# A change to a kernel

A Trainium2 kernel in Tile. Each change is traced through the code before it is run; then its result is given, and at the end why.

## The inputs

From the reference program:

~~~python
D_MODEL = 1024
BATCH = 1
SEQ = 4096
DEPTH = 2
DEC_BATCH = 8
DEC_SEQ = 16
PAST_LEN = 2048
CHUNK = 64
N_A_LAYERS = DEPTH // 2
N_B_LAYERS = DEPTH - N_A_LAYERS
D_RNN = D_MODEL
N_RG_BLOCKS = 4
RG_BLOCK = D_RNN // N_RG_BLOCKS
CONV_WIDTH = 4
RG_C = 8.0
N_HEADS = 16
HEAD_DIM = 64
N_KV_HEADS = 2
GROUP = N_HEADS // N_KV_HEADS
WINDOW = 128
WIN_CHUNKS = WINDOW // CHUNK
EPS = 1e-6
kernel_name = "yoco_rglru_swa_sink_stream_step"
_drawn_inputs = setup_inputs
def setup_inputs(seed: int = 0) -> dict:
    key = jax.random.key(seed)
    ks = iter(jax.random.split(key, 32))
    nrm = lambda shape, scale: jax.random.normal(next(ks), shape, jnp.float32) * scale
    f32 = jnp.float32
    kv_len = min(WINDOW, PAST_LEN)
    u = jax.random.uniform(next(ks), (N_A_LAYERS, D_RNN), f32, 0.9, 0.999)
    a_base = u ** (1.0 / RG_C)
    a_lambda = jnp.log(a_base) - jnp.log1p(-a_base)
    return {
        "x_prompt": nrm((BATCH, SEQ, D_MODEL), 1.0),
        "x_sample": nrm((DEC_BATCH, DEC_SEQ, D_MODEL), 1.0),
        "cache_k": nrm((DEC_BATCH, kv_len, N_KV_HEADS, HEAD_DIM), 1.0),
        "cache_v": nrm((DEC_BATCH, kv_len, N_KV_HEADS, HEAD_DIM), 1.0),
        "state_conv": nrm((N_A_LAYERS, DEC_BATCH, CONV_WIDTH - 1, D_RNN), 1.0),
        "state_rglru": nrm((N_A_LAYERS, DEC_BATCH, D_RNN), 0.5),
        "a_norm": 1.0 + nrm((N_A_LAYERS, D_MODEL), 0.02),
        "a_w_in": nrm((N_A_LAYERS, D_MODEL, 2 * D_RNN), D_MODEL ** -0.5),
        "a_conv_w": nrm((N_A_LAYERS, CONV_WIDTH, D_RNN), CONV_WIDTH ** -0.5),
        "a_conv_b": nrm((N_A_LAYERS, D_RNN), 0.02),
        "a_gate_a_w": nrm((N_A_LAYERS, N_RG_BLOCKS, RG_BLOCK, RG_BLOCK), RG_BLOCK ** -0.5),
        "a_gate_a_b": nrm((N_A_LAYERS, D_RNN), 0.02),
        "a_gate_x_w": nrm((N_A_LAYERS, N_RG_BLOCKS, RG_BLOCK, RG_BLOCK), RG_BLOCK ** -0.5),
        "a_gate_x_b": nrm((N_A_LAYERS, D_RNN), 0.02),
        "a_lambda": a_lambda,
        "a_w_out": nrm((N_A_LAYERS, D_RNN, D_MODEL), D_RNN ** -0.5),
        "kv_norm": 1.0 + nrm((D_MODEL,), 0.02),
        "w_kv": nrm((D_MODEL, 2 * N_KV_HEADS * HEAD_DIM), D_MODEL ** -0.5),
        "k_norm": 1.0 + nrm((HEAD_DIM,), 0.02),
        "b_norm": 1.0 + nrm((N_B_LAYERS, D_MODEL), 0.02),
        "b_w_in": nrm((N_B_LAYERS, D_MODEL, 2 * N_HEADS * HEAD_DIM), D_MODEL ** -0.5),
        "q_norm": 1.0 + nrm((N_B_LAYERS, HEAD_DIM), 0.02),
        "sinks": nrm((N_B_LAYERS, N_HEADS), 0.5),
        "b_w_out": nrm((N_B_LAYERS, N_HEADS * HEAD_DIM, D_MODEL), (N_HEADS * HEAD_DIM) ** -0.5),
    }
def setup_inputs(seed=0):
    import zlib
    import numpy as np
    out = dict(_drawn_inputs(seed))
    spreads = {}
    factors = {'a_norm': 2.806,
     'a_gate_a_b': 8.0,
     'a_gate_x_b': 7.769,
     'kv_norm': 2.813,
     'k_norm': 2.894,
     'b_norm': 8.0,
     'q_norm': 8.0,
     'sinks': 34.256}
    for name, (base, spread) in spreads.items():
        noise = np.random.default_rng([zlib.crc32(name.encode()), seed]).standard_normal(out[name].shape)
        drawn = base * np.exp(spread * noise) if base else spread * noise
        out[name] = __import__('jax').numpy.asarray(drawn.astype(out[name].dtype))
    for name, factor in factors.items():
        out[name] = (out[name] * factor).astype(out[name].dtype)
    return out
~~~

## The kernel

This version passes the check below. Parts that the changes do not touch are left out, as marked.

~~~python
from contextlib import ExitStack
import concourse.bass as bass
import concourse.tile as tile
from concourse import mybir
# ... lines 5 to 10 stand in the diff
AF = mybir.ActivationFunctionType
OP = mybir.AluOpType
AX = mybir.AxisListType.X
PSUM = bass.MemoryType.PSUM
DRAM = bass.MemoryType.DRAM
P = 128
KT = 8
NB = 256
NS = 128
EPS = 1e-6
XS = 64.0
V_AN, V_CW, V_CB, V_BA, V_BX, V_LAM, V_KN, V_BN, V_QN = 0, 1, 5, 6, 7, 8, 9, 10, 11
OGS = 2.0 ** -38
# ... lines 24 to 28 left out
def after(e, i):
# ... lines 30 to 45 left out
        nc.vector.tensor_scalar(x, v, scale, eps, op0=OP.mult, op1=OP.add)
    else:
        nc.vector.scalar_tensor_tensor(x, v, scale, eps, op0=OP.mult, op1=OP.add)
# ... lines 49 to 51 left out
    for _ in range(3):
# ... lines 53 to 58 left out
    e.nc.vector.tensor_tensor_reduce(mx, mx, fac, scale=1.0, scalar=2.0 ** -100, op0=OP.mult, op1=OP.max, accum_out=m1)
    return m1
def absmax_all(e, m1, tag):
    nc = e.nc
    ps = e.ps_s.tile([P, 512], F32, name="pss")[:, :P]
    nc.tensor.matmul(ps, m1.to_broadcast([P, P]), e.ident, start=True, stop=True)
    m2 = e.sm.tile([P, 1], F32, name="m2" + tag)
    nc.vector.tensor_reduce(m2, ps, axis=AX, op=OP.max)
    return m2
def inv_scale(e, m1, up, tag):
    nc = e.nc
    m = absmax_all(e, m1, tag)
    nc.vector.tensor_scalar(m.bitcast(U32), m.bitcast(U32), 0x7F800000, None, op0=OP.bitwise_and)
    s = e.sm.tile([P, 1], F32, name="is" + tag)
# ... lines 73 to 80 stand in the diff
        self.raw = [w[:, k + 2] for k in range(n_in)]
        for h in range(0, n_in, 3):
            g = min(h + 3, n_in)
            e.load(w[:, h + 2:g + 2], src[:, h:g])
        self.src = src[:, n_in:]
        self.mx = e.sm.tile([P, len(ranges)], F32, name=f"mx{len(ranges)}", bufs=2 if len(ranges) < 8 else 3)
        self.largest(range(n_in))
# ... lines 88 to 96 stand in the diff
            for k, t in enumerate(ends):
                self.e.load(t, self.src[:, k])
        else:
            self.e.load(ends, self.src)
            ends = [ends[:, k] for k in range(2)]
        n = len(self.raw)
        self.raw += ends
# ... lines 104 to 106 left out
        self.fac = fac
        self.m1 = absmax_rows(self.e, self.mx, facabs, "w")
        return self
    def finish(self):
        e, nc, w = self.e, self.e.nc, self.w
        wid = w.shape[2]
        s_, si = e.col(), e.col()
# ... lines 114 to 119 left out
        for i, (k, c0, c1) in enumerate(self.ranges[self.pool:], self.pool):
            r = self.raw[k][:, c0:c1]
            nc.gpsimd.tensor_tensor(r, r, gs[:, i:i + 1].to_broadcast([P, c1 - c0]), op=OP.mult)
        for i, (k, c0, c1) in enumerate(self.ranges):
            f, r = w[:, k].bitcast(F16), self.raw[k][:, c0:c1]
            hi, lo = f[:, c0:c1], f[:, wid + c0:wid + c1]
            if i < self.pool:
                nc.scalar.activation(hi, r, AF.Copy, scale=gs[:, i:i + 1])
                self.ready = nc.vector.scalar_tensor_tensor(lo, r, gs[:, i:i + 1], hi, op0=OP.mult, op1=OP.subtract)
            else:
                nc.scalar.activation(hi, r, AF.Copy)
                nc.gpsimd.tensor_tensor(lo, r, hi, op=OP.subtract)
        return s_, si
# ... lines 133 to 141 stand in the diff
    for st in range(n // P):
        for i, q in enumerate(sq):
            nc.tensor.matmul(ss_ps[:, st:st + 1], q[:, st * P:(st + 1) * P], e.ones, start=i == 0, stop=i == len(sq) - 1)
def add_squares(e, acc, x, n):
    nc = e.nc
    q = e.tmp.tile([P, 2, NB], F32, name="sq" if acc is not None else e.t_acc, bufs=2 if acc is not None else e.b_acc)[:, :, :n]
# ... lines 148 to 152 left out
def fold(e, acc, n, one=None):
    if one is None:
        one = e.tmp.tile([P, NB], F32, name=e.t_one, bufs=e.b_one)[:, :n]
# ... lines 156 to 164 left out
    ps = e.ps_s.tile([P, 512], F32, name="pss")
# ... lines 166 to 169 left out
    ps = e.ps_s.tile([P, 512], F32, name="pss")
    for st in range(n // P):
        nc.tensor.matmul(ps[:, st * P:(st + 1) * P], r[:, st:st + 1].to_broadcast([P, P]), e.ident, start=True, stop=True)
    sb = e.tmp.tile([P, NB], F32, name="Rb", bufs=1)[:, :n]
    nc.scalar.activation(sb, ps[:, :n], AF.Copy)
    return sb
def normed(e, xts, R, n):
    nc = e.nc
    out = []
    for x in xts:
        t = e.tmp.tile([P, 2, NB], F32, name="sq")[:, :, :n]
        nc.gpsimd.tensor_tensor(t, x, R.unsqueeze(1).to_broadcast([P, 2, n]), op=OP.mult)
        hl = e.tmp.tile([P, 2, 2, NB], F16, name="xn", bufs=e.n_xn)
# ... lines 183 to 186 left out
def mm3(e, ps, w, x, ks):
    nc = e.nc
    for i, k in enumerate(ks):
        for j, (a, b) in enumerate(PASSES):
            nc.tensor.matmul(ps, w(k, a), x(k, b), start=(i == 0 and j == 0), stop=(i == len(ks) - 1 and j == 2))
        if i % (2 if ps.shape[-1] > NB else 4) == (1 if ps.shape[-1] > NB else 3):
            yield
def run(gen):
    for _ in gen:
        pass
def weave(gens, sides):
    i = 0
    for f in sides.get(0, ()):
        f()
    for g in gens:
        for _ in g:
            i += 1
            for f in sides.get(i, ()):
                f()
    return i
# ... lines 207 to 213 left out
def a_weights_head(e):
# ... lines 215 to 220 left out
    nc.scalar.activation(t, t, AF.Exp, scale=-1.0)
# ... lines 222 to 238 left out
    e.vabs = e.keep.tile([P, 12, KT], F32, name="vabs")
# ... lines 240 to 259 left out
        setattr(e, nm, e.keep.tile([P, w, KT], F32, name=nm))
    e.gW = [e.wp.tile([P, 2, 2, 512], F32, name=f"w4{h}") for h in "ab"]
# ... lines 262 to 272 stand in the diff
    v = e.vec
    w = e.prep[p][0]
    s, si = w.finish()
    e.wA.append(w.w)
    js = slice(2 * p, 2 * p + 2)
# ... lines 278 to 282 left out
    sg = e.col()
    nc.vector.tensor_scalar(sg, us, 0.5, None, op0=OP.mult)
# ... lines 285 to 287 left out
    ub, fac = work[:, 14:15], work[:, 16:20]
# ... lines 289 to 310 left out
def a_pair_gates(e, p):
    nc = e.nc
    _, gi = e.prep[p][1].finish()
    sga = e.col()
    nc.vector.tensor_scalar(sga, gi, 0.5, None, op0=OP.mult)
    e.sga.append(sga)
def a_out_load(e):
    ends = e.big.tile([P, 4, 512], F32, name="hghl")
    e.wO = [prep_slot(e, 5 + o, e.ins["a_w_out"][o], e.one8, e.one8, ends[:, 2 * o:2 * o + 2]) for o in range(2)]
def a_out_finish(e):
    e.soi = [w.finish()[1] for w in e.wO]
    e.wO = [w.w for w in e.wO]
class BlockA:
    def __init__(self, e, bi):
        self.e, self.bi = e, bi
        self.sample = bi < 0
        self.n = NS if self.sample else NB
        self.st = {}
        self.acc = self.half = None
        self.src = e.ins["xs"] if self.sample else e.ins["xp"][bi]
    def load_x(self, p):
        e = self.e
        t = e.tmp.tile([P, 2, NB], F32, name="xt", bufs=e.n_xt)[:, :, :self.n]
        e.load(t, self.src[:, 2 * p:2 * p + 2, :])
        return t
    def load(self, early=False):
        e, n = self.e, self.n
        if early and self.sample:
            x = e.big.tile([P, KT, NB], F32, name="hg")[:, :, :n]
            self.x = [x[:, 2 * p:2 * p + 2] for p in range(4)]
            for h in range(2):
                e.load(x[:, 4 * h:4 * h + 4], self.src[:, 4 * h:4 * h + 4])
        else:
            self.x = [self.load_x(p) for p in range(4)]
        if not early:
            self.sq = sum_squares(e, self.x, n)
# ... lines 347 to 352 left out
        ps = [e.ps_g.tile([P, 512], F32, name="pg") for _ in range(n // P)]
        for p in range(4):
            q = e.tmp.tile([P, 2, NB], F32, name="sq")[:, :, :n]
# ... lines 356 to 371 left out
        self.mx = e.sm.tile([P, 4], F32, name="amax")
    def proj(self, p, half, mid=None):
        e, n = self.e, self.n
        W = e.wA[p]
        ps = e.ps_m.tile([P, 2, NB], F32, name="pm")[:, :, :n]
# ... lines 377 to 386 left out
            hg = [e.tmp.tile([P, 2, NB], F32, name="xt", bufs=e.n_xt).rearrange("p a (b c) -> p (a b) c", b=2) for _ in range(2)]
# ... lines 388 to 420 left out
        self.st[p] = [xc, xhl]
# ... lines 422 to 425 left out
        nc.scalar.activation(v, pg, AF.Tanh, scale=e.sgate[p])
# ... lines 427 to 434 left out
        for w_, ps in enumerate((pr, pi)):
# ... lines 436 to 476 left out
    def split(self):
        e, n, nc = self.e, self.n, self.e.nc
        s, si = dyn_scale(e, self.mx, "h")
        if self.sample:
            h = [e.tmp.tile([P, 2, 2, NB], F16, name="xn", bufs=e.n_xn).rearrange("p a b c -> p a (b c)") for _ in range(2)]
            h = [t.rearrange("p a (k n) -> p a k n", k=4) for t in h]
            self.hl = [[h[k // 4][:, x, k % 4] for k in range(KT)] for x in range(2)]
            pair = lambda p, x: h[p // 2][:, x, p % 2 * 2:p % 2 * 2 + 2]
        else:
            h = e.big.tile([P, 2, KT, NB], F16, name="hghl")
            self.hl = [[h[:, x, k] for k in range(KT)] for x in range(2)]
            pair = lambda p, x: h[:, x, 2 * p:2 * p + 2]
        for p in range(4):
            src = self.hg[p]
            hi, lo = (pair(p, x) for x in range(2))
            nc.scalar.activation(hi, src, AF.Copy, scale=s)
            nc.vector.scalar_tensor_tensor(lo, src, s, hi, op0=OP.mult, op1=OP.subtract)
        self.inv = e.sm.tile([P, 2], F32, name="oinv")
        for o in range(2):
            nc.vector.tensor_tensor(self.inv[:, o:o + 1], si, e.soi[o], op=OP.mult)
    def out(self, o):
        e, n, nc, hl = self.e, self.n, self.e.nc, self.hl
        ps = e.ps_m.tile([P, 2, NB], F32, name="pm")[:, :, :n]
        W = e.wO[o // 2]
        for t in range(2):
            c = (o % 2) * 2 + t
            run(mm3(e, ps[:, t], lambda k, a: part(W, k, a, c * P, c * P + P), lambda k, b: hl[b][k],
                range(KT)))
        x = self.load_x(o)
        nc.vector.scalar_tensor_tensor(x, ps, self.inv[:, o // 2:o // 2 + 1], x, op0=OP.mult, op1=OP.add)
        e.store(e.x1[self.bi][:, 2 * o:2 * o + 2, :], x)
        self.acc = add_squares(e, self.acc, x, n)
        if o == 3:
            self.acc = fold(e, self.acc, n)
# ... lines 511 to 518 left out
def layer_a(e):
    bs = BlockA(e, -1)
    blocks = [BlockA(e, i) for i in range(e.nblk)]
    b0 = blocks[0]
# ... lines 523 to 568 left out
    prev = b0
    for i in range(1, e.nblk):
        b = blocks[i]
        nxt = blocks[i + 1] if i + 1 < e.nblk else None
        first, last = i == 1, nxt is None
# ... lines 574 to 629 left out
        prev = b
# ... lines 631 to 644 left out
def cache_load(e):
    nc = e.nc
    mx = e.sm.tile([P, 6], F32, name="mxc", bufs=1)
    for i in range(6):
        t = e.tmp.tile([P, 2, NB], F32, name="sq")
# ... lines 650 to 657 left out
    gqa = e.sm.tile([P, 1], F32, name="gqa", bufs=1)
    nc.scalar.activation(gqa, e.gqc, AF.Abs)
    e.mc = [absmax_rows(e, mx[:, 0:4], gqa.to_broadcast([P, 4]), "c"), absmax_rows(e, mx[:, 4:6], e.one8[:, 0:2], "c")]
def cache_max(e):
    for c, m in zip((e.mk, e.mv), e.mc):
        e.nc.vector.tensor_scalar(c, absmax_all(e, m, "c"), 1.0 / XS, None, op0=OP.mult)
def b_q_load(e, g, ends):
# ... lines 665 to 671 stand in the diff
    nc.vector.tensor_scalar(t, s, XS, None, op0=OP.mult)
    nc.vector.tensor_tensor(t, t, t, op=OP.mult)
    nc.vector.tensor_scalar(t, t, EPS, None, op0=OP.mult)
    nc.vector.tensor_copy(cols, t.to_broadcast(list(cols.shape)))
def b_rest(e, p, ends):
    p.rest(ends).factors(e.vec[:, V_BN], e.vabs[:, V_BN])
def b_q_finish(e, g):
    b_eps(e, e.wQ[g].finish()[0], e.eps[:, 8 * g:8 * g + 8])
    e.wQ[g] = e.wQ[g].w
# ... lines 681 to 689 left out
def b_gate_load(e, g, ends):
# ... lines 691 to 697 stand in the diff
    t = e.col()
    nc.vector.tensor_scalar(t, si, 0.5 / XS, None, op0=OP.mult)
    e.bsg.append(t)
    nc.vector.tensor_scalar(e.rf[:, 4 * g:4 * g + 4], e.one8[:, 0:4], t, None, op0=OP.mult)
    e.wG[g] = e.wG[g].w
def b_out_load(e):
    ends = e.big.tile([P, 4, 512], F32, name="hghl")
    e.wOb = [prep_slot(e, 5 + o, e.ins["b_w_out"][o], e.rf, e.rf, ends[:, 2 * o:2 * o + 2]) for o in range(2)]
def b_out_finish(e):
    nc = e.nc
    for o in range(2):
        _, si = e.wOb[o].finish()
        for x, c in enumerate((e.oc, e.oc_s)):
            nc.vector.tensor_tensor(e.oi[o][x], si, c, op=OP.mult)
            nc.vector.tensor_scalar(e.oi[o][x], e.oi[o][x], 1.0 / OGS, None, op0=OP.mult)
    e.wOb = [w.w for w in e.wOb]
def b_consts(e):
    nc = e.nc
    store = e.wp.tile([P, 2048], F32, name="w4b")
    used = [0]
    def k(shape, nm):
        n, a = 1, used[0]
        for d in shape[1:]:
            n *= d
        used[0] = a + n
        t = store[:, a:a + n]
        return t if len(shape) == 2 else t.rearrange("p (a b) -> p a b", a=shape[1])
# ... lines 725 to 730 left out
    nc.vector.tensor_reduce(fm, f, axis=AX, op=OP.max, apply_absolute_value=True)
# ... lines 732 to 738 left out
        return t, ti
# ... lines 740 to 753 stand in the diff
    nc.vector.tensor_tensor(mk, e.mk, fm, op=OP.max)
    Fs, Fsi = scaled(mk, "Fc")
# ... lines 756 to 761 left out
    nc.vector.tensor_scalar(e.nsfs, e.nsfs, Fsi, None, op0=OP.mult)
# ... lines 763 to 779 left out
    nc.vector.tensor_scalar(e.oc, e.ukv, 4.0, None, op0=OP.mult)
# ... lines 781 to 786 stand in the diff
    e.vs12 = k([P, 1], "vs12")
    nc.vector.memset(e.vs12, 2.0 ** -12)
class BlockB:
    def __init__(self, e, bi, before=None):
# ... lines 791 to 807 stand in the diff
    def norm(self):
        e, n = self.e, self.n
        c = 2 * e.nblk if self.sample else 2 * self.bi
# ... lines 811 to 814 left out
    def kv(self, st):
        e, nc = self.e, self.e.nc
        ps = e.ps_m.tile([P, 512], F32, name="pm")[:, :256]
        x = self.lhs(st)
        yield from mm3(e, ps, lambda k, b: x(k, b), lambda k, a: part(e.wKV, k, a, 0, 256), range(KT))
        kf = e.tmp.tile([P, 2, 64], F32, name="kf")
        nc.scalar.activation(kf, ps[:, 0:128].rearrange("p (h d) -> p h d", d=64), AF.Copy)
        vt = e.tmp.tile([P, 2, 128], F16, name="vt", bufs=4)
        sc = e.vns if self.sample else e.vs12
# ... lines 824 to 836 stand in the diff
            self.ss[st] = self.e.sm.tile([P, 18], F32, name="ss18")
        return self.ss[st]
    def last(self, st):
        return not self.sample and self.bi == self.e.nblk - 1 and st == 1
    def q(self, st, g):
        e, nc = self.e, self.e.nc
        ps = e.ps_m.tile([P, 512], F32, name="pm")
# ... lines 844 to 847 left out
        sq = e.tmp.tile([P, 2, NB], F32, name="sq").rearrange("p a (h d) -> p (a h) d", d=64)
        nc.gpsimd.tensor_tensor(sq, qf, qf, op=OP.mult)
        nc.vector.tensor_reduce(self.sums(st)[:, 8 * g:8 * g + 8], sq, axis=AX, op=OP.add)
        self.qf.append(qf)
        if g and not self.sample:
            self.qk_norm(st)
# ... lines 854 to 860 stand in the diff
            nc.vector.tensor_tensor(self.ko, kf, e.gk.unsqueeze(1).to_broadcast([P, 2, 64]), op=OP.mult)
            dst = e.outs["s_new" if self.sample else "p_kv"]
            e.store(dst[:, 0], self.ko)
# ... lines 864 to 889 stand in the diff
            self.sg = e.big.tile([P, KT, NB], F32, name="hg")
        W = e.wG[p // 2]
        ps = e.ps_m.tile([P, 2, NB], F32, name="pm")[:, :, :n]
        for t in range(2):
            c = (p % 2) * 2 + t
            yield from mm3(e, ps[:, t], lambda k, a: part(W, k, a, c * P, c * P + P), lambda k, b: self.xn[k // 2][:, b, k % 2, :n],
                range(KT))
# ... lines 897 to 910 stand in the diff
            for j2 in (0, 2):
# ... lines 912 to 974 stand in the diff
        rv = e.tmp.tile([P, 2, 256], F32, name="s", bufs=4)
        e.load(rv[:, :, 0:128], e.ins["cache_vT"][:, 2 * j:2 * j + 2])
# ... lines 977 to 984 stand in the diff
            ps = e.ps_a.tile([P, 2, 256], F32, name="pa")
            s2 = e.tmp.tile([P, 2, 256], F32, name="s", bufs=4)[:, :, 0:144]
            negm = e.sm.tile([P, 2], F32, name="negms")
            den = e.sm.tile([P, 2], F32, name="dens")
            for g in range(2):
                ql = self.Q[0, g][:, b].rearrange("p h t -> p (h t)")
                for h in range(2):
                    nc.tensor.matmul(ps[:, g, 0:128], ql, c_[:, x, h, 128 * g:128 * g + 128], start=h == 0, stop=h == 1)
                for h in range(2):
                    nc.tensor.matmul(ps[:, g, 128:144], ql, kT[:, 2 * g + h, 16 * b:16 * b + 16], start=h == 0, stop=h == 1)
            for g in range(2):
                nc.vector.tensor_tensor_reduce(s2[:, g], ps[:, g, 0:144], e.bias_s[:, g], scale=e.nsfs[:, g:g + 1],
                                               scalar=e.nsink_s[:, g:g + 1], op0=OP.add, op1=OP.min,
                                               accum_out=negm[:, g:g + 1])
# ... lines 999 to 1046 stand in the diff
    d = e.sm.tile(w, F32, name=f"d{w[1]}")
    r = e.sm.tile(w, F32, name=f"ri{w[1]}")
    nc.vector.tensor_tensor(d, negm, nsink, op=OP.subtract)
    nc.scalar.activation(d, d, AF.Exp)
    nc.vector.tensor_tensor(d, d, den, op=OP.add)
    nc.vector.tensor_scalar(d, d, 2.0 ** -10, None, op0=OP.mult)
    nc.vector.reciprocal(r, d)
    return r
def layer_b(e, prev, tail):
    e.store(e.outs["s_old"], e.ins["cache_tail"])
    bs = BlockB(e, -1)
# ... lines 1058 to 1065 stand in the diff
    prev.out(2)
    prev.out(3)
    run(bs.q(0, 0))
    b_q_finish(e, 1)
    tail.split()
    run(bs.kv(0))
# ... lines 1072 to 1082 left out
    b0 = BlockB(e, 0)
# ... lines 1084 to 1087 left out
    units = [(0, 0), (0, 1), (1, 0), (1, 1)]
    last, nxt = None, b0
    for i in range(e.nblk + 1):
        b = nxt
        nxt = BlockB(e, i + 1, b) if i + 1 < e.nblk else None
        sides = {}
        at = lambda i, f: sides.setdefault(i, []).append(f)
        def score_at(gen, first, step, n=4):
            for j in range(n):
# ... lines 1097 to 1103 stand in the diff
            value_at(last, (1, 1), 20)
        else:
            sc = [bs.sample_scores(j) for j in range(4)]
# ... lines 1107 to 1121 stand in the diff
        dense = [b.kv(0), b.kv(1)] + [b.q(st, g) for st in range(2) for g in range(2)]
        old = last or bs
        if last is None:
# ... lines 1125 to 1131 stand in the diff
def tile_kernel(ctx, tc, ins, outs):
    nc = tc.nc
    e = Env()
    e.nc, e.tc, e.ins, e.outs = nc, tc, ins, outs
    e.nblk = ins["xp"].shape[0]
    pool = lambda name, bufs, **k: ctx.enter_context(tc.tile_pool(name=name, bufs=bufs, **k))
# ... lines 1138 to 1142 left out
    e.load = lambda o, i: nc.sync.dma_start(o, i)
    e.store = lambda o, i: nc.sync.dma_start(o, i)
    e.cols = e.keep.tile([P, 96], F32, name="cols")
    e.ones = e.col()
    nc.vector.memset(e.ones, 1.0 / 1024)
    e.one8 = e.keep.tile([P, KT], F32, name="one8")
# ... lines 1149 to 1152 left out
    e.vec = e.keep.tile([P, 12, KT], F32, name="vec")
    nc.sync.dma_start(e.vec, ins["vecs"])
    e.r1 = e.keep.tile([P, 2 * e.nblk + 1], F32, name="r1")
    e.x1 = {b: e.dram.tile([P, KT, NB if b >= 0 else NS], F32, name=f"x1_{b}") for b in range(-1, e.nblk)}
    ctx.enter_context(tc.manual_schedule(engines={mybir.EngineType.PE}))
    with ExitStack() as a:
        e.n_xt, e.n_xn, e.xn_lo = 6, 8, nc.vector
        e.t_acc, e.b_acc, e.t_one, e.b_one = "sr", 1, "ssum", 1
        e.tmp = a.enter_context(tc.tile_pool(name="tmpa", bufs=2))
        psum = lambda name, bufs: a.enter_context(tc.tile_pool(name=name, bufs=bufs, space=PSUM))
        e.ps_m, e.ps_g, e.ps_s = psum("psm", 5), psum("psg", 2), psum("pss", 1)
        prev, tail = layer_a(e)
    with ExitStack() as b:
        e.n_xt, e.n_xn, e.xn_lo = 4, 4, nc.gpsimd
        e.t_acc, e.b_acc, e.t_one, e.b_one = "s", 4, "s", 4
        e.tmp = b.enter_context(tc.tile_pool(name="tmpb", bufs=2, reuse_waits="tile"))
        psum = lambda name, bufs: b.enter_context(tc.tile_pool(name=name, bufs=bufs, space=PSUM, reuse_waits="tile"))
        e.ps_m, e.ps_a, e.ps_v, e.ps_s = psum("psm", 3), psum("psa", 2), psum("psv", 2), psum("psb", 1)
        layer_b(e, prev, tail)
def pack(inputs):
# ... lines 1173 to 1185 left out
    vec = [g["a_norm"][0], *g["a_conv_w"][0], g["a_conv_b"][0], g["a_gate_a_b"][0], g["a_gate_x_b"][0],
           g["a_lambda"][0], g["kv_norm"], g["b_norm"][0], np.tile(g["q_norm"][0], 16)]
# ... lines 1188 to 1191 left out
    slot = lambda m: m.reshape(KT, P, 2, 512).transpose(2, 1, 0, 3)
    r["b_q"] = c(slot(bw[:, :1024]))
    perm = np.arange(1024).reshape(2, 8, 64).transpose(1, 0, 2).reshape(-1)
    r["b_gate"] = c(slot(bw[:, 1024:][:, perm]))
    r["b_w_out"] = c(slot(g["b_w_out"][0][perm]))
# ... lines 1197 to 1203 stand in the diff
    r["cache_kT"] = c(np.concatenate([kt, kt], 0))
    r["cache_vT"] = c(cv.transpose(1, 0, 2, 3).reshape(P, 8, 128))
    r["cache_tail"] = c(np.stack([ck[:, 16:], cv[:, 16:]], 0).reshape(2, 8, 112 * 128))
    f = np.float32
# ... lines 1208 to 1220 stand in the diff
def out_shapes(nb):
    return {"yp": (nb, P, KT, NB), "ys": (P, KT, NS), "p_kv": (P, 2, 2, 64), "s_new": (P, 2, 2, 64),
            "s_old": (2, 8, 112 * 128), "p_conv": (P, KT, 3), "p_h": (P, KT), "s_conv": (P, KT, 8, 3), "s_h": (P, KT, 8)}
def unpack(o):
    import numpy as np
    c = np.ascontiguousarray
# ... lines 1227 to 1236 left out
def kernel(**inputs):
# ... lines 1238 to 1241 left out
    ins = {n: nc.dram_tensor(f"in_{n}_dram", a.shape, mybir.dt.from_np(a.dtype), kind="ExternalInput").ap()
           for n, a in packed.items()}
    shapes = out_shapes(packed["xp"].shape[0])
    outs = {n: nc.dram_tensor(f"out_{n}_dram", s, F32, kind="ExternalOutput").ap() for n, s in shapes.items()}
# ... lines 1246 to 1249 left out
~~~

## The check

Each version is built for the chip and then run in the instruction-level simulator with its race detector on. The run must end, and the outputs must be finite and agree with the reference within bounds. A version can fail by a data race, a semaphore race, a deadlock, NaN or inf, wrong values, a read of memory that it has not written, or a refusal by the build. The simulator fills memory that was never written with NaN and refuses most reads of bytes that still belong to an earlier tile. Tile gives a tile its slot at its first write; tiles of one tag take their slots in the order in which the code first writes them, while other ready work may be reordered; a deadlock over slots is found when the kernel is built. The race detector takes semaphore waits and drains, with what follows from them, as order. Queue order serves between TensorE's matmuls and transposes, except in the row-tile case below; on another engine it does not order a compute instruction's write after an earlier compute instruction's read, whatever the distance. It also counts as data races, when nothing orders them, two engines on one PSUM bank and 32-partition quadrant, reads included; two matmuls from different row tiles of one tiling mode into one bank and quadrant; and two Pool instructions in which different Q7 cores both read or both write the same 16 partitions, the cores being counted from each operand's start partition. A wait on an engine's compute instruction covers its earlier compute instructions. Most reads of SBUF or PSUM bytes last written under another tensor's name are refused, padding included.

## Change 1, to the kernel above

~~~diff
--- before.py
+++ after.py
@@ -5,6 +5,7 @@
 from concourse.masks import make_identity
 from concourse._compat import with_exitstack
 F16 = mybir.dt.float16
+BF16 = mybir.dt.bfloat16
 F32 = mybir.dt.float32
 U32 = mybir.dt.uint32
 I32 = mybir.dt.int32
@@ -73,8 +74,9 @@
     nc.vector.tensor_scalar(s.bitcast(I32), m.bitcast(I32), -1.0, float((2 * 127 + 6 + up) << 23), op0=OP.mult, op1=OP.add)
     return s, m
 class Prep:
-    def __init__(self, e, w, src, ranges, ends, pool):
+    def __init__(self, e, w, src, ranges, ends, pool, act=()):
         nc = e.nc
+        self.act = act
         self.e, self.w, self.ranges, self.pool = e, w, ranges, pool
         pieces, wid = w.shape[1:]
         n_in = pieces - 2
@@ -88,9 +90,13 @@
         if ends is not None:
             self.rest(ends)
     def largest(self, pieces):
+        e = self.e
         for i, (k, c0, c1) in enumerate(self.ranges):
-            if k in pieces:
-                self.e.nc.vector.tensor_reduce(self.mx[:, i:i + 1], self.raw[k][:, c0:c1], axis=AX, op=OP.max,
+            if k in pieces and k in self.act:
+                junk = e.tmp.tile([P, 512], BF16, name="junk", bufs=1)[:, :c1 - c0]
+                e.nc.scalar.activation(junk, self.raw[k][:, c0:c1], AF.Abs, accum_out=self.mx[:, i:i + 1])
+            elif k in pieces:
+                e.nc.vector.tensor_reduce(self.mx[:, i:i + 1], self.raw[k][:, c0:c1], axis=AX, op=OP.max,
                                                apply_absolute_value=True)
     def rest(self, ends):
         if isinstance(ends, list):
@@ -133,9 +139,9 @@
 def part(w, k, a, c0, c1):
     n = w.shape[-1]
     return w[:, k].bitcast(F16)[:, a * n + c0:a * n + c1]
-def prep_slot(e, slot, src, fac, facabs, ends, wid=512, pool=6):
+def prep_slot(e, slot, src, fac, facabs, ends, wid=512, pool=6, act=()):
     w = e.wp.tile([P, KT, wid], F32, name=f"w{slot}")
-    p = Prep(e, w, src, [(k, 0, wid) for k in range(KT)], ends, pool)
+    p = Prep(e, w, src, [(k, 0, wid) for k in range(KT)], ends, pool, act)
     return p.factors(fac, facabs) if ends is not None else p
 def col_sums(e, sq, n, ss_ps):
     nc = e.nc
@@ -262,11 +268,11 @@
     e.raw_g, e.raw_in = (e.wp.tile([P, KT, 512], F32, name=f"w{i}") for i in (5, 6))
     e.wA, e.useff, e.sgate, e.sga, e.prep = [], [], [], [], {}
 def a_pair_load(e, p):
-    w = prep_slot(e, p, e.ins["a_w_in"][p], e.vec[:, V_AN], e.vabs[:, V_AN], e.raw_in[:, 2 * p:2 * p + 2], pool=6 if p else 8)
+    w = prep_slot(e, p, e.ins["a_w_in"][p], e.vec[:, V_AN], e.vabs[:, V_AN], e.raw_in[:, 2 * p:2 * p + 2], pool=6 if p else 8, act=(1, 3, 5) if p else (1, 3, 5, 7))
     e.prep[p] = [w]
 def a_pair_gload(e, p):
     g = Prep(e, e.gW[p // 2][:, p % 2], e.ins["a_gates"][p],
-             [(w_, 256 * c, 256 * c + 256) for w_ in range(2) for c in range(2)], e.raw_g[:, 2 * p:2 * p + 2], 0)
+             [(w_, 256 * c, 256 * c + 256) for w_ in range(2) for c in range(2)], e.raw_g[:, 2 * p:2 * p + 2], 0, (0,))
     e.prep[p].append(g)
 def a_pair_in(e, p):
     nc = e.nc
@@ -665,7 +671,7 @@
     if g == 0:
         e.wQ = []
         e.eps = e.keep.tile([P, 18], F32, name="epsqk")
-    e.wQ.append(prep_slot(e, g, e.ins["b_q"][g], e.vec[:, V_BN], e.vabs[:, V_BN], ends, pool=4))
+    e.wQ.append(prep_slot(e, g, e.ins["b_q"][g], e.vec[:, V_BN], e.vabs[:, V_BN], ends, pool=4, act=(0, 2, 4)))
 def b_eps(e, s, cols):
     nc = e.nc
     t = e.sm.tile([P, 1], F32, name="epst")
@@ -691,7 +697,7 @@
     if g == 0:
         e.wG, e.bsg = [], []
         e.rf = e.keep.tile([P, KT], F32, name="rfo")
-    e.wG.append(prep_slot(e, 2 + g, e.ins["b_gate"][g], e.vec[:, V_BN], e.vabs[:, V_BN], ends, pool=5))
+    e.wG.append(prep_slot(e, 2 + g, e.ins["b_gate"][g], e.vec[:, V_BN], e.vabs[:, V_BN], ends, pool=5, act=(0, 2, 4) if g == 0 else ()))
 def b_gate_finish(e, g):
     nc = e.nc
     _, si = e.wG[g].finish()
@@ -740,14 +746,15 @@
     Fs, Fsi = scaled(fm, "F")
     e.fkp = k([P, 64], "fkp")
     nc.vector.tensor_scalar(e.fkp, f, Fs, None, op0=OP.mult)
-    e.qsc = k([P, 2, 18], "qsc")
+    e.qsc = k([P, 18], "qsc")
     nc.sync.dma_start(e.qsc, e.ins["qsc"])
-    e.nsf = k([P, 16], "nsf")
-    nc.vector.tensor_scalar(e.nsf, e.qsc[:, 1, 0:16], Fsi, None, op0=OP.mult)
-    e.bias = k([P, 2, 256], "bias")
+    e.nsf = k([P, 8], "nsf")
+    nc.sync.dma_start(e.nsf, e.ins["nsf_p"])
+    nc.vector.tensor_scalar(e.nsf, e.nsf, Fsi, None, op0=OP.mult)
+    e.bias = k([P, 192], "bias")
     nc.sync.dma_start(e.bias, e.ins["bias_p"])
     nc.vector.tensor_scalar(e.bias, e.bias, Fs, None, op0=OP.mult)
-    e.nsink = k([P, 16], "nsink")
+    e.nsink = k([P, 8], "nsink")
     nc.sync.dma_start(e.nsink, e.ins["sink_p"])
     nc.vector.tensor_scalar(e.nsink, e.nsink, -1.0, None, op0=OP.mult)
     mk = e.sm.tile([P, 1], F32, name="mk", bufs=1)
@@ -781,6 +788,7 @@
     e.oc_s = k([P, 1], "oc_s")
     nc.vector.tensor_scalar(e.oc_s, e.vsi, 2.0 ** -10, None, op0=OP.mult)
     e.cc0 = k([P, 768], "cc0").bitcast(F16).rearrange("p (a b c) -> p a b c", a=2, b=2)
+    e.kh = k([P, 256], "kh").bitcast(F16).rearrange("p (a b c d) -> p a b c d", a=2, b=2, c=2)
     e.oi = []
     for o in range(2):
         e.oi.append((k([P, 1], f"oi{o}"), k([P, 1], f"ois{o}")))
@@ -791,17 +799,17 @@
         self.e, self.bi = e, bi
         self.sample = bi < 0
         self.n = NS if self.sample else NB
-        self.T, self.Q, self.PT, self.hl = {}, {}, {}, None
+        self.V, self.Q, self.PT, self.hl = {}, {}, {}, None
+        self.kT = e.tmp.tile([P, 4, 384], F16, name="kT")
         self.ss, self.kf, self.qf = {}, {}, []
-        self.before = before
-    def prev(self, st):
-        if st:
-            return self.T[0]
-        return self.before.T[1] if self.before else None
-    def load_x(self, p):
+        self.before, self.after = before, None
+        if before:
+            before.after = self
+    def load_x(self, p, c0=0, c1=None):
         e = self.e
-        t = e.tmp.tile([P, 2, NB], F32, name="xt", bufs=e.n_xt)[:, :, :self.n]
-        e.load(t, e.x1[self.bi][:, 2 * p:2 * p + 2, :])
+        c1 = c1 or self.n
+        t = e.tmp.tile([P, 2, NB], F32, name="xt", bufs=e.n_xt)[:, :, :c1 - c0]
+        e.load(t, e.x1[self.bi][:, 2 * p:2 * p + 2, c0:c1])
         return t
     def load(self):
         self.x = [self.load_x(p) for p in range(4)]
@@ -824,13 +832,17 @@
         nc.scalar.activation(vt[:, 0], ps[:, 128:256], AF.Copy, scale=sc)
         nc.vector.scalar_tensor_tensor(vt[:, 1], ps[:, 128:256], sc, vt[:, 0], op0=OP.mult, op1=OP.subtract)
         if self.sample or self.last(st):
-            kvo = e.tmp.tile([P, 2, 2, 384], F16, name="cc", bufs=1).rearrange("p a b c -> p (a b c)").bitcast(F32)
+            kvo = e.tmp.tile([P, NB], F32, name="Rb", bufs=1)
             self.ko, self.vo = kvo[:, 0:128].rearrange("p (h d) -> p h d", d=64), kvo[:, 128:256]
             nc.vector.tensor_scalar(self.vo, ps[:, 128:256], e.ukv, None, op0=OP.mult)
         sq = e.tmp.tile([P, 2, NB], F32, name="sq")[:, 0, 0:128].rearrange("p (h d) -> p h d", d=64)
         nc.gpsimd.tensor_tensor(sq, kf, kf, op=OP.mult)
         nc.vector.tensor_reduce(self.sums(st)[:, 16:18], sq, axis=AX, op=OP.add)
-        self.T[st] = (None, vt)
+        vx = e.tmp.tile([P, 2, 2, 128], F16, name="vx", bufs=4)
+        for i in range(2):
+            for j in range(2):
+                e.load(vx[64 * j:64 * j + 64, i], vt[64 * i:64 * i + 64])
+        self.V[st] = vt, vx
         self.kf[st] = kf
     def sums(self, st):
         if st not in self.ss:
@@ -854,7 +866,7 @@
     def qk_norm(self, st):
         e, nc = self.e, self.e.nc
         r = rsqrt(e, self.ss[st], 1.0 / 64, e.eps, "q")
-        nc.vector.tensor_tensor(r, r, e.qsc[:, 0], op=OP.mult)
+        nc.vector.tensor_tensor(r, r, e.qsc, op=OP.mult)
         kf = self.kf.pop(st)
         nc.vector.tensor_tensor(kf, kf, bc(r[:, 16:18], 64), op=OP.mult)
         if self.sample or self.last(st):
@@ -864,26 +876,35 @@
             e.store(dst[:, 1].rearrange("p h d -> p (h d)"), self.vo)
         fk = e.fks if self.sample else e.fkp
         nc.vector.tensor_tensor(kf, kf, fk.unsqueeze(1).to_broadcast([P, 2, 64]), op=OP.mult)
-        kh = e.tmp.tile([P, 2, 2, 2, 64], F16, name="kh", bufs=1)
+        kh = e.kh
         k2 = kf.unsqueeze(2).to_broadcast([P, 2, 2, 64])
         nc.scalar.activation(kh[:, :, 0], k2, AF.Copy)
         nc.vector.tensor_tensor(kh[:, :, 1], k2, kh[:, :, 0], op=OP.subtract)
-        kT = e.tmp.tile([P, 4, P], F16, name="kT", bufs=4)
-        nc.sync.dma_start_transpose(out=kT, in_=kh.rearrange("p a b c d -> p (a b c d)"))
-        self.T[st] = (kT, self.T[st][1])
+        places = [self.kT[:, :, P + P * st:2 * P + P * st]]
+        if st and self.after:
+            places.append(self.after.kT[:, :, 0:P])
+        for kT in places:
+            nc.sync.dma_start_transpose(out=kT, in_=kh.rearrange("p a b c d -> p (a b c d)"))
         for g in range(2):
             qf = self.qf.pop(0)
             qh = e.tmp.tile([P, 8, 2, 64], F16, name="qh")
             nc.vector.tensor_tensor(qf, qf, bc(r[:, 8 * g:8 * g + 8], 64), op=OP.mult)
             nc.scalar.activation(qh[:, :, 0], qf, AF.Copy)
             nc.gpsimd.tensor_tensor(qh[:, :, 1], qf, qh[:, :, 0], op=OP.subtract)
-            qT = e.tmp.tile([P, 8, P], F16, name="qT", bufs=4)
-            nc.sync.dma_start_transpose(out=qT, in_=qh.rearrange("p a b c -> p (a b c)"))
+            if self.sample or not self.before:
+                qr = e.tmp.tile([P, 2, NB], F32, name="sq").rearrange("p a b -> p (a b)").bitcast(F16)
+            else:
+                qr = e.tmp.tile([P, 2, 2, 384], F16, name="cc", bufs=1).rearrange("p a b c -> p (a b c)")[:, 0:KT * P]
+            qr = qr.rearrange("p (a b) -> p a b", b=P)
+            nc.sync.dma_start_transpose(out=qr, in_=qh.rearrange("p a b c -> p (a b c)"))
             if self.sample:
                 qs = e.tmp.tile([P, 8, 8, 16], F16, name="qT", bufs=4)
-                nc.vector.tensor_copy(qs, qT.rearrange("p h (b t) -> p b h t", t=16))
-                qT = qs
-            self.Q[st, g] = qT
+                nc.vector.tensor_copy(qs, qr.rearrange("p h (b t) -> p b h t", t=16))
+            else:
+                qs = e.tmp.tile([P, 4, 2, 2, 64], F16, name="qT", bufs=4)
+                for c in range(2):
+                    nc.gpsimd.tensor_copy(qs[:, :, c], qr.rearrange("p (a y) (c t) -> p a c y t", y=2, t=64)[:, :, c])
+            self.Q[st, g] = qs
     def gate(self, p):
         e, n, nc = self.e, self.n, self.e.nc
         if p == 0:
@@ -897,14 +918,16 @@
         sg = self.sg[:, 2 * p:2 * p + 2, :n]
         nc.scalar.activation(sg, ps, AF.Tanh, scale=e.bsg[p // 2])
         nc.vector.scalar_tensor_tensor(sg, sg, 1.0, ps, op0=OP.add, op1=OP.mult)
-    def scores(self, st, hh):
+    def scores(self, st, c):
         e, nc = self.e, self.e.nc
-        kT = self.T[st][0]
-        prev = self.prev(st)
-        lo = 128 if prev is None else 0
-        self.PT[st, hh] = []
+        k0 = 128 * st + 64 * c
+        lo = 0 if st or self.before else 128 - 64 * c
+        C = slice(max(lo, 128 - 128 * c), 192 - 128 * c)
+        T = slice(max(lo, 64 * c), 128 + 64 * c)
+        hi0, loC = (0, 192) if c == 0 else (64, 0)
+        self.PT[st, c] = []
         for g in range(2):
-            qT = self.Q[st, g]
+            qT = self.Q[st, g].rearrange("p a c y t -> p a c (y t)")
             negm = e.sm.tile([P, 4], F32, name="negm")
             den = e.sm.tile([P, 4], F32, name="den")
             ss = []
@@ -912,63 +935,65 @@
                 ps = e.ps_a.tile([P, 2, 256], F32, name="pa")
                 s_ = e.tmp.tile([P, 2, 256], F32, name="s", bufs=4)
                 for y in range(2):
-                    i = 4 * hh + j2 + y
                     for x in range(2):
-                        if prev is not None:
-                            nc.tensor.matmul(ps[:, y, 0:128], qT[:, i], prev[0][:, 2 * g + x], start=x == 0, stop=x == 1)
-                    for x in range(2):
-                        nc.tensor.matmul(ps[:, y, 128:256], qT[:, i], kT[:, 2 * g + x], start=x == 0, stop=x == 1)
+                        nc.tensor.matmul(ps[:, y, lo:192], qT[:, j2 + y, c],
+                                         self.kT[:, 2 * g + x, k0 + lo:k0 + 192], start=x == 0, stop=x == 1)
                 for y in range(2):
                     j = j2 + y
-                    h = 8 * g + 4 * hh + j
-                    nc.vector.tensor_tensor_reduce(s_[:, y, lo:], ps[:, y, lo:], e.bias[:, h % 2, lo:],
+                    h = 4 * g + j
+                    nc.vector.tensor_tensor_reduce(s_[:, y, lo:192], ps[:, y, lo:192], e.bias[:, lo:],
                                                    scale=e.nsf[:, h:h + 1], scalar=e.nsink[:, h:h + 1], op0=OP.add,
                                                    op1=OP.min, accum_out=negm[:, j:j + 1])
-                    nc.scalar.activation(s_[:, y, lo:], s_[:, y, lo:], AF.Exp, bias=negm[:, j:j + 1], scale=-1.0,
+                    nc.scalar.activation(s_[:, y, lo:192], s_[:, y, lo:192], AF.Exp, bias=negm[:, j:j + 1], scale=-1.0,
                                          accum_out=den[:, j:j + 1])
                     ss.append(s_[:, y])
                 if j2 == 0:
                     yield
-            h0 = 8 * g + 4 * hh
-            ri = softmax_inv(e, negm, e.nsink[:, h0:h0 + 4], den)
-            ph = e.tmp.tile([P, 4, 2, 256], F16, name="ph")
-            if prev is None:
-                nc.gpsimd.memset(ph[:, :, :, 0:128], 0.0)
+            ri = softmax_inv(e, negm, e.nsink[:, 4 * g:4 * g + 4], den)
+            ph = e.tmp.tile([P, 4, 384], F16, name="ph")
+            if lo:
+                nc.gpsimd.memset(ph, 0.0)
             for j in range(4):
-                nc.scalar.activation(ph[:, j, 0, lo:], ss[j][:, lo:], AF.Copy, scale=ri[:, j:j + 1])
-                nc.vector.scalar_tensor_tensor(ph[:, j, 1, lo:], ss[j][:, lo:], ri[:, j:j + 1], ph[:, j, 0, lo:],
-                                               op0=OP.mult, op1=OP.subtract)
-            pT = e.tmp.tile([P, 4, 4, P], F16, name="pT")
-            nc.sync.dma_start_transpose(out=pT.rearrange("p a b c -> p (a b) c"),
-                                        in_=ph.rearrange("p a b c -> p (a b c)"))
-            self.PT[st, hh].append(pT)
+                hi = ph[:, j, hi0:hi0 + 192]
+                nc.scalar.activation(hi[:, lo:], ss[j][:, lo:192], AF.Copy, scale=ri[:, j:j + 1])
+                for cols, to in ((C, loC), (T, 256)):
+                    n = cols.stop - cols.start
+                    if n > 0:
+                        nc.vector.scalar_tensor_tensor(ph[:, j, to:to + n], ss[j][:, cols], ri[:, j:j + 1], hi[:, cols],
+                                                       op0=OP.mult, op1=OP.subtract)
+            pT = e.tmp.tile([P, 4, 3, P], F16, name="pT")
+            nc.sync.dma_start_transpose(out=pT.rearrange("p a b c -> p (a b) c"), in_=ph.rearrange("p a b -> p (a b)"))
+            self.PT[st, c].append(pT)
             yield
-    def values(self, st, hh):
+    def values(self, st, c):
         e, nc = self.e, self.e.nc
-        vt = self.T[st][1]
-        prev = self.prev(st)
-        PT = self.PT.pop((st, hh))
+        tiles = {-1: self.before.V[1] if self.before else None, **self.V}
+        PT = self.PT.pop((st, c))
         po = e.ps_v.tile([P, 512], F32, name="po")
-        prods = [(1, vt, 0), (1, vt, 1), (3, vt, 0)]
-        if prev is not None:
-            prods = [(0, prev[1], 0), (0, prev[1], 1), (2, prev[1], 0)] + prods
-        for i, (b, V, x) in enumerate(prods):
+        VT, VC = tiles[st - 1 + c], tiles[st - c]
+        bC, bT = 1 - c, c
+        prods = []
+        if VT:
+            prods += [(bT, VT[0][:, 0]), (bT, VT[0][:, 1]), (2, VT[0][:, 0])]
+        if VC:
+            prods += [(bC, VC[1][:, c, 0]), (bC, VC[1][:, c, 1])]
+        for i, (b, V) in enumerate(prods):
             for g in range(2):
-                nc.tensor.matmul(po[64 * g:64 * g + 64, :], V[:, x, 64 * g:64 * g + 64], PT[g][:, :, b, :], start=i == 0,
+                nc.tensor.matmul(po[64 * g:64 * g + 64, :], V[:, 64 * g:64 * g + 64], PT[g][:, :, b, :], start=i == 0,
                                  stop=i == len(prods) - 1)
-        og = self.sg[:, 4 * hh:4 * hh + 4, P * st:P * st + P]
-        nc.vector.scalar_tensor_tensor(og, po.rearrange("p (i q) -> p i q", q=P), OGS, og, op0=OP.mult, op1=OP.mult)
-    def split(self, st, hh):
+        og = self.sg[:, :, P * st + 64 * c:P * st + 64 * c + 64]
+        nc.vector.scalar_tensor_tensor(og, po.rearrange("p (i q) -> p i q", q=64), OGS, og, op0=OP.mult, op1=OP.mult)
+    def split(self, q0, q1):
         e, nc = self.e, self.e.nc
         if self.hl is None:
             self.hl = e.big.tile([P, 2, KT, NB], F16, name="hghl")
-        sl = (slice(None), slice(4 * hh, 4 * hh + 4), slice(P * st, P * st + P))
+        sl = (slice(None), slice(None), slice(q0, q1))
         og, hi = self.sg[sl], self.hl[:, 0][sl]
         nc.scalar.activation(hi, og, AF.Copy)
         nc.gpsimd.tensor_tensor(self.hl[:, 1][sl], og, hi, op=OP.subtract)
     def sample_scores(self, j):
         e, nc = self.e, self.e.nc
-        kT = self.T[0][0]
+        kT = self.kT[:, :, P:2 * P]
         c_ = e.tmp.tile([P, 2, 2, 384], F16, name="cc", bufs=1) if j % 2 else e.cc0
         raw = e.tmp.tile([P, 2, 256], F32, name="s", bufs=4)
         e.load(raw, e.ins["cache_kT"][:, 2 * j:2 * j + 2])
@@ -977,8 +1002,8 @@
         for src, x0, x1, f in ((raw, 0, 256, e.fcs), (rv[:, :, 0:128], 256, 384, e.vs)):
             nc.scalar.activation(c_[:, :, 0, x0:x1], src, AF.Copy, scale=f)
             nc.vector.scalar_tensor_tensor(c_[:, :, 1, x0:x1], src, f, c_[:, :, 0, x0:x1], op0=OP.mult, op1=OP.subtract)
-        ph = e.tmp.tile([P, 4, 2, 256], F16, name="ph").rearrange("p a b c -> p a (b c)")
-        nc.gpsimd.memset(ph[:, :, 256:512], 0.0)
+        ph = e.tmp.tile([P, 4, 384], F16, name="ph")
+        nc.gpsimd.memset(ph[:, :, 256:384], 0.0)
         yield
         for x in range(2):
             b = 2 * j + x
@@ -999,48 +1024,49 @@
                 nc.scalar.activation(s2[:, g], s2[:, g], AF.Exp, bias=negm[:, g:g + 1], scale=-1.0, accum_out=den[:, g:g + 1])
             ri = softmax_inv(e, negm, e.nsink_s, den)
             for g in range(2):
-                for x0, x1, h0, l0 in ((0, 128, 0, 128), (128, 144, 256 + 16 * b, 384 + 16 * b)):
+                for x0, x1, h0, l0 in ((0, 128, 0, 128), (128, 144, 256 + 16 * (b % 4), 320 + 16 * (b % 4))):
                     w = x1 - x0
                     nc.scalar.activation(ph[:, 2 * x + g, h0:h0 + w], s2[:, g, x0:x1], AF.Copy, scale=ri[:, g:g + 1])
                     nc.vector.scalar_tensor_tensor(ph[:, 2 * x + g, l0:l0 + w], s2[:, g, x0:x1], ri[:, g:g + 1],
                                                    ph[:, 2 * x + g, h0:h0 + w], op0=OP.mult, op1=OP.subtract)
             yield
-        pT = e.tmp.tile([P, 4, 4, P], F16, name="pT")
+        pT = e.tmp.tile([P, 4, 3, P], F16, name="pT")
         nc.sync.dma_start_transpose(out=pT.rearrange("p a b c -> p (a b) c"), in_=ph.rearrange("p a b -> p (a b)"))
         self.PT[j] = pT, c_
         yield
     def sample_values(self, j):
         e, nc = self.e, self.e.nc
-        vt = self.T[0][1]
+        vx = self.V[0][1]
         pT, c_ = self.PT.pop(j)
         if j % 2 == 0:
             self.po = e.ps_v.tile([P, 4, 128], F32, name="po")
         po = self.po
         for x in range(2):
             vc = lambda h, g: c_[:, x, h, 256 + 64 * g:320 + 64 * g]
-            vn = lambda h, g: vt[:, h, 64 * g:64 * g + 64]
-            prods = [(0, vc, 0), (0, vc, 1), (1, vc, 0), (2, vn, 0), (2, vn, 1), (3, vn, 0)]
+            vn = lambda h, g: vx[:, (2 * j + x) // 4, h, 64 * g:64 * g + 64]
+            prods = [(0, vc, 0), (0, vc, 1), (1, vc, 0), (2, vn, 0), (2, vn, 1)]
             for i, (blk, V, h) in enumerate(prods):
                 for g in range(2):
                     nc.tensor.matmul(po[64 * g:64 * g + 64, 2 * (j % 2) + x], V(h, g), pT[:, 2 * x + g, blk], start=i == 0,
-                                     stop=i == 5)
+                                     stop=i == 4)
         if j % 2 == 0:
             return
         pv = po.rearrange("p b (i t) -> p b i t", t=16)
         for i in range(KT):
             og = self.sg[:, i, 32 * (j - 1):32 * (j + 1)].rearrange("p (b t) -> p b t", t=16)
             nc.vector.scalar_tensor_tensor(og, pv[:, :, i], OGS, og, op0=OP.mult, op1=OP.mult)
-    def out(self, o):
-        e, n, nc, hl = self.e, self.n, self.e.nc, self.hl
+    def out(self, o, c0=0, c1=None):
+        e, nc, hl = self.e, self.e.nc, self.hl
+        c1 = c1 or self.n
         dst = e.outs["ys"] if self.sample else e.outs["yp"][self.bi]
-        ps = e.ps_m.tile([P, 2, NB], F32, name="pm")[:, :, :n]
+        ps = e.ps_m.tile([P, 2, NB], F32, name="pm")[:, :, :c1 - c0]
         W = e.wOb[o // 2]
         for t in range(2):
             c = (o % 2) * 2 + t
-            yield from mm3(e, ps[:, t], lambda k, a: part(W, k, a, c * P, c * P + P), lambda k, b: hl[:, b, k, :n], range(KT))
-        x = self.load_x(o)
+            yield from mm3(e, ps[:, t], lambda k, a: part(W, k, a, c * P, c * P + P), lambda k, b: hl[:, b, k, c0:c1], range(KT))
+        x = self.load_x(o, c0, c1)
         nc.vector.scalar_tensor_tensor(x, ps, e.oi[o // 2][self.sample], x, op0=OP.mult, op1=OP.add)
-        e.store(dst[:, 2 * o:2 * o + 2, :], x)
+        e.store(dst[:, 2 * o:2 * o + 2, c0:c1], x)
 def softmax_inv(e, negm, nsink, den):
     nc = e.nc
     w = list(den.shape)
@@ -1058,8 +1084,8 @@
     bs.load()
     b_gate_load(e, 1, None)
     for p in (e.wQ[1], e.wG[0]):
-        t = e.tmp.tile([P, 4, 2, 256], F16, name="ph").rearrange("p a b c -> p (a b c)").bitcast(F32)
-        b_rest(e, p, t.rearrange("p (a b) -> p a b", a=2))
+        b_rest(e, p, [e.tmp.tile([P, 8, P], F16, name="qT", bufs=4).rearrange("p a b -> p (a b)").bitcast(F32)
+                      for _ in range(2)])
     b_rest(e, e.wG[1], [e.tmp.tile([P, 512], F32, name="s", bufs=4) for _ in range(2)])
     b_consts(e)
     bs.norm()
@@ -1097,7 +1123,12 @@
                 at(int(first + step * j), lambda: next(gen, None))
         def value_at(blk, u, pos):
             at(pos, lambda: blk.values(*u))
-            at(pos, lambda: blk.split(*u))
+            at(pos, lambda: blk.split(P * u[0] + 64 * u[1], P * u[0] + 64 * u[1] + 64))
+        if b is None:
+            value_at(last, (1, 0), 0)
+            value_at(last, (1, 1), 10)
+            weave([last.out(o, P * st, P * st + P) for st in range(2) for o in range(4)], sides)
+            break
         if last is not None:
             score_at(last.scores(1, 1), 0, 3)
             value_at(last, (1, 0), 8)
@@ -1107,15 +1138,16 @@
             for j in range(4):
                 score_at(sc[j], 5 * j + 6, 1, 4)
                 at(5 * j + 15, lambda j=j: bs.sample_values(j))
-        if b is None:
-            weave([iter(range(32))], sides)
-            for o in range(4):
-                run(last.out(o))
-            break
-        for j, u in enumerate(units[:3]):
-            score_at(b.scores(*u), 22 + 10 * j, 2.5)
-        value_at(b, (0, 0), 40)
-        value_at(b, (0, 1), 50)
+        if nxt:
+            for j, u in enumerate(units[:3]):
+                score_at(b.scores(*u), 22 + 10 * j, 2.5)
+            value_at(b, (0, 0), 40)
+            value_at(b, (0, 1), 50)
+        else:
+            for j, u in enumerate(units):
+                score_at(b.scores(*u), 20 + 8 * j, 2)
+            value_at(b, (0, 0), 36)
+            value_at(b, (0, 1), 44)
         if nxt:
             at(36, nxt.load)
             at(36, nxt.norm)
@@ -1125,7 +1157,7 @@
             at(2, prev.rstd1)
             at(6, tail.rstd1)
             at(20, lambda: b_out_finish(e))
-            at(31, lambda: [bs.split(0, hh) for hh in range(2)])
+            at(31, lambda: bs.split(0, NS))
         weave(dense + [b.gate(p) for p in range(4)] + [old.out(o) for o in range(4)], sides)
         last = b
 @with_exitstack
@@ -1197,7 +1229,7 @@
     r["w_kv"] = c(g["w_kv"].reshape(KT, P, 256).transpose(1, 0, 2))
     qk = np.stack([g["q_norm"][0], g["k_norm"]], 0)
     r["qk_norm"] = c(np.broadcast_to(qk[None], (P, 2, 64)))
-    r["sink_p"] = c(np.broadcast_to(g["sinks"][0][None], (P, 16)))
+    r["sink_p"] = c(np.repeat(g["sinks"][0].reshape(8, 2).T, 64, 0))
     r["sink_s"] = c(np.broadcast_to(g["sinks"][0].reshape(2, 8).T[:, None], (8, 16, 2)).reshape(P, 2))
     ck, cv = g["cache_k"], g["cache_v"]
     kt = ck.transpose(3, 0, 2, 1).reshape(64, 8, 256)
@@ -1208,13 +1240,12 @@
     slopes = (f(2.0) ** (f(-8.0) * np.arange(1, 17, dtype=f) / f(16))).astype(f)
     ps = f(16) * f(2) ** (np.arange(1, 17) // 2).astype(f)
     one = np.ones(2, f)
-    r["qsc"] = c(np.broadcast_to(np.stack([np.append(ps, one), np.append(-1 / ps, one)], 0)[None], (P, 2, 18)).astype(f))
+    r["qsc"] = c(np.broadcast_to(np.append(ps, one)[None], (P, 18)).astype(f))
+    r["nsf_p"] = c(np.repeat(-1 / ps.reshape(8, 2).T, 64, 0).astype(f))
     r["qsc_s"] = c(np.broadcast_to(-1 / ps.reshape(2, 8).T[:, None], (8, 16, 2)).reshape(P, 2).astype(f))
-    q, k = np.arange(P)[:, None], np.arange(-P, P)[None]
-    seen = (k // 64 <= q // 64) & (k // 64 >= q // 64 - 2)
-    b0 = -np.abs(q - k).astype(f)
+    dist = np.abs(np.arange(64)[:, None] - np.arange(-P, 64)[None]).astype(f)
     sl = (slopes * ps).astype(f)
-    r["bias_p"] = c(np.stack([np.where(seen, sl[h] * b0, f(-1e20)) for h in range(2)], 1).astype(f))
+    r["bias_p"] = c(np.concatenate([-sl[y] * dist for y in range(2)], 0).astype(f))
     ds = np.abs(np.arange(16)[:, None] + 128 - np.arange(144)[None]).astype(f)
     r["bias_s"] = c((-sl.reshape(2, 8).T[:, None, :, None] * ds[None, :, None, :]).reshape(P, 2, 144).astype(f))
     return r
~~~

### Trace

1. Hunks, in order.
 - `BF16` is added.
 - `Prep` takes `act`; `largest` uses an ACT `Abs` with `accum_out` into an `mx` column and a BF16 tile of tag `junk` (bufs=1) for those pieces.
 - `prep_slot`, `a_pair_load`, `a_pair_gload`, `b_q_load` and `b_gate_load` pass `act`.
 - `b_consts`: `qsc`, `nsf`, `bias`, `nsink` shrink; `e.kh` joins the `w4b` store.
 - `BlockB`: one `kT` [P,4,384] per block (2 slots), `after` links, `load_x` by column range.
 - `kv`: `kvo` moves to tag `Rb`; `vx` (4 slots) is filled by four DMAs.
 - `qk_norm`: `kT` may go to two places; `qr` sits in `sq` or `cc`, then `qT`.
 - `scores`, `values` and `split` work by 64-query chunk; `ph`/`pT` shrink to 384 columns.
 - Sample paths use `vx`; `out` takes a column range; `b_rest` ends move to tag `qT`.
 - `layer_b`: new schedules for the last block and the tail.
 - `pack`: `sink_p`, `nsf_p`, `qsc`, `bias_p` follow.

2. `act` pieces. Does a sum in a column of maxima break the scale? A sum of magnitudes is never below the largest magnitude, so no overflow follows. For 512 near-normal weights the sum is about 410 against a maximum near 3.5, about seven bits lost out of the hi/lo pair. The scale and its inverse both come from the same `m1`, so they stay consistent. ScalarE writes SBUF in BF16 and gives its accumulator in fp32, and each `mx` column still has one writer. Closed, with some precision spent.

3. Store size. The change in words is `kh` +256, `qsc` -18, `nsf` -8, `bias` 512 to 192 (-320), `nsink` -8: net -98. The store of 2048 held the larger sum. `nsf` is loaded by `nc.sync.dma_start(e.nsf, e.ins["nsf_p"])` before it is scaled, and `nsf_p` is packed.

4. Window geometry. With st=0, c=0 and no earlier block, lo=128 and k0=0, so keys 128..192 of `kT` are read. With c=1, lo=64 and k0=64: 128..256. With st=1, c=1: k0=192, keys 192..384. Columns 0..128 of b0's `kT` have no writer, and these bounds never touch them. For later blocks, `places.append(self.after.kT[:, :, 0:P])` fills them. Query rows are (y t); `bias_p` stacks y then 64 rows, and `nsf_p` and `sink_p` use column 4g+j for heads 2(4g+j)+y. These agree.

5. `ph` blocks. c=0: hi in 0..192, C lo (columns 128..192) at 192..256, T lo (0..128) at 256..384. c=1: hi in 64..256, C lo (0..64) at 0..64, T lo (64..192) at 256..384. All 384 columns are covered; shortened cases are under `if lo: memset`. In `values`, c=0 uses bC=1, bT=0 with own chunk 0 duplicated across both halves of `vx`; c=1 uses bC=0, bT=1 with chunk 1 of the earlier tile. The pairs agree. In the sample path, 256+16(b%4) and 320+16(b%4) meet `vx` chunk b//4, which also agrees.

6. `kT` slots: could b1's first write, in b0's `qk_norm(1)`, block the kernel? It needs the slot of `bs.kT`, read until `sample_scores(3)`. Those matmuls depend on neither b1's `kT` nor b0's `Q[1, g]`, and PE keeps program order with b0's `scores(1, 0)` later, at 42. b0's `Q[1, *]` likewise need the `qT` slots of the sample queries and get them after the same matmuls. For b2, b0's `scores(1, 1)` runs at 0..9 of trip 1, before the write after step 20. No cycle appears in the printed lines. Lines 1072 to 1087, which place the sample's `qk_norm`, are left out.

7. `vt`/`vx`, 4 slots: b_i takes the slots of b_{i-2}, whose tiles were last read in trip i-1. Holds.

8. The schedule; count `weave` steps. `mm3` yields at i=3,7 for width up to 256 and at i=1,3,5,7 for 512. `kv` has `[:, :256]`: 2 yields each, 4 in all. `q` has a [P,512] `ps`: 4 each, 16 in all, to step 20 (its call is in lines 844 to 847, left out, but the width is printed). `gate` runs `mm3` for t=0,1 on `ps[:, t]` of 256 columns: 4 per p. gate(0) yields at 21..24, gate(1) at 25..28, gate(2) at 29..32, gate(3) at 33..36. `out` takes 37..52.

9. What is done at step 36? gate(3)'s fourth yield follows i=7 of t=1, inside `mm3`. Its tail, `nc.scalar.activation(sg, ps, AF.Tanh, ...)` and the multiply into `sg = self.sg[:, 2 * p:2 * p + 2, :n]`, is issued only when the generator resumes, after `for f in sides.get(i, ())` has run for i=36. Rows 6 and 7 of `self.sg` have no writer in the program until then.

10. Who reads `sg` at 36? Trip 0 and middle trips have `value_at(b, (0, 0), 40)`, past the tail: sound. In trip 15, with 16 blocks of 256, `nxt` is None and the new branch has `value_at(b, (0, 0), 36)`. That calls `values(0, 0)`, whose `og = self.sg[:, :, P * st + 64 * c:...]` now takes all eight rows and is both read and written. Removed code took four rows at 40. `split(0, 64)` follows at the same step and copies the same eight rows.

11. Could dependency tracking rescue that order? Dependencies follow the traced program. The read of rows 6 and 7 is traced before gate(3)'s writes, so it has nothing to wait for, and gate(3)'s later write comes after it. The `hg` slot was last written under an earlier block's tile, or not at all, for those bytes. Gate(0..2) did write rows 0..5, so the tile has its slot. The read is of unowned bytes on every schedule.

12. Remaining: the last trip's scores end at 44+6=50 of 52 steps, so all run. In the tail, `value_at(last, (1, 0), 0)` and `(1, 1)` at 10 come before `out` on columns 128..256 (st=1, steps 17 on), which is in order. `Rb` in the last block has no later norm to meet.

13. Weighing: the step-36 read in the last block is certain from the yield count. It would be stopped as a read of bytes this tile has not written, before any output value is compared. The precision spent by the sums and the hidden slot order are only possible faults. The forecast is a refused read. The one doubt is the unprinted `mm3` call of `q`; a smaller yield count there would move 36 past the tail.

Verdict before the run: it reads memory that it has not written, or goes out of bounds (chance of passing: 8 in 100).

### Result

The version read memory that it had not written, or went out of bounds.

~~~text
RuntimeError: Attempt to read data for sbuf tensor hg_36384 (id: 3405) accessed memory that's potentially conflicting with
  - hg_35230 (line 911, id: 3282)
~~~

## Trying a fix

Step 10, on step 8's count, found this: the message's `hg_36384` (id 3405) is likely the last block's `self.sg`, and `hg_35230` (id 3282, line 911) the earlier `hg` tile still owning rows 6 and 7. The value call must follow `gate(3)`'s tail.

~~~diff
--- before.py
+++ after.py
@@ -1147,5 +1147,5 @@
             for j, u in enumerate(units):
                 score_at(b.scores(*u), 20 + 8 * j, 2)
-            value_at(b, (0, 0), 36)
+            value_at(b, (0, 0), 37)
             value_at(b, (0, 1), 44)
         if nxt:
~~~

Step 37 is the first yield of `old.out(0)`, so `gate(3)` has issued its tail and all eight rows are written before `values(0, 0)` reads them. The call still precedes the second part of `scores(1, 0)` at 38, so the two `pT` slots come free in an order without a cycle. The count leaves no spare step and rests on `q` giving four yields. A fault hidden later, in the tail or the precision, remains possible; passing is more likely. Chance of passing: 77 in 100.

The patched version passed the check.

The pass fits the try's count: the read fails at 36 and is accepted at 37, after `gate(3)`'s tail. The patch moves only the last block's `values(0, 0)` and its `split`, so the pass shows that the refused read was theirs. It was not run on a chip. The patch cures the fault by moving the reader behind its writer, and gives up one step of earliness for `values(0, 0)` and its `split`. "still owning rows 6 and 7" is the schedule's inference; the message names no rows. The other trips' call at 40 and `values(0, 1)` at 44 already come late enough.

## Why change 1 failed

The deciding rule, that bytes of an earlier tile may not be read, is the checker's, shown by the message; the order is the code's. A chip would be harmed too: it would multiply stale rows and copy the products into `self.hl`, which `out` reads, and gate(3) would then overwrite the products in `self.sg` (not run). The passing kernel took rows 0 to 3 at 40 and rows 4 to 7 at 50, after every gate.

The trace in hindsight. The forecast was right; steps 8 to 10 decided it. Step 11 left open whether the bytes belonged to an earlier `hg` tile or to none; the message names an earlier tile.

Step 8 rested on the unprinted `mm3` call in `q`, taken from the printed [P, 512] `ps`. A failure at 36 and a pass at 37 fit that count and remove step 13's doubt that 36 might lie past the tail.

Step 6 left open where the sample's `qk_norm` runs; the patched version was built and ran to its end, so no slot deadlock lies there. It keeps the sums of step 2, and its outputs agree with the reference, so whatever precision the sums cost stays within the bounds. Step 2's seven bits are bits of range, not bits lost from every element: `inv_scale` makes the scale a power of two, and an fp16 value loses bits to a smaller one only where it falls below fp16's normal range.

To carry over. When a change makes side work consume more rows of a tile, or moves it earlier in a woven schedule, count the generator yields up to the last writer of those rows. Code that follows a yield, the final one included, is issued only after the side work of that step.
